# Transformer trunk with Winograd-form FFNs and forget-gate and differential attention

A Trainium2 kernel in Tile, and a series of changes to it. Each change is traced through the code, then its result is given.

The kernel runs two layers, each with an FFN, an attention mixer and a second FFN, over 512 tokens of width 1024 held in four `xs` tiles. Each FFN is cut into parts by `PARTS_OF`; a part runs seven block products per matrix (except the very first gate-up, which `first_part` multiplies directly) in the order of a string such as `STEADY`, and `done` combines the results or adds them to `xs`. Most weights arrive by DMA in raw tiles, are split into high and low `F32R` halves, and pass through the `G0` to `G4` ring, so each of their products is formed from three matmuls. The mixer interleaves projections, softmax, probability transposes and value products, with PSUM banks shared through tag `a` (three slots) and tag `b` (five slots). Dependencies between engines follow the order in which the code touches each tile, and a tile on a reused slot waits for the earlier tile's last access.

## The inputs

The reference program's inputs, by name, type and shape:

~~~text
x: float32 [1, 512, 1024]
ffn1_norm: float32 [2, 1024]
ffn1_w_gate_up: float32 [2, 1024, 5632]
ffn1_w_down: float32 [2, 2816, 1024]
mix_norm: float32 [2, 1024]
w_in: float32 [2, 1024, 3080]
forget_bias: float32 [2, 8]
lambda_q1: float32 [2, 64]
lambda_k1: float32 [2, 64]
lambda_q2: float32 [2, 64]
lambda_k2: float32 [2, 64]
diff_subln: float32 [2, 128]
w_out: float32 [2, 1024, 1024]
ffn2_norm: float32 [2, 1024]
ffn2_w_gate_up: float32 [2, 1024, 5632]
ffn2_w_down: float32 [2, 2816, 1024]
final_norm: float32 [1024]
~~~

## The kernel

This version passes the check below. Parts that the changes do not touch are left out, as marked.

~~~python
import math
from contextlib import ExitStack
import concourse.bass as bass
import concourse.tile as tile
from concourse import mybir
from concourse._compat import with_exitstack
F32 = mybir.dt.float32
F32R = mybir.dt.float32r
BF16 = mybir.dt.bfloat16
AF = mybir.ActivationFunctionType
ALU = mybir.AluOpType
AX = mybir.AxisListType
P = 128
S = 512
D = 1024
KT = D // P
KP = KT // 2
FF = 2816
DEPTH = 2
FOX_H = 8
DIFF_H = 4
NB = S // P
EPS = 1e-5
WARM = 10
V_BANKS = "aaab"
LAG = 1
LEAD = 70
TARGET = [128, 228, 280, 334, 380, 466, 478, 512, 520, 552, 564, 594, 612]
PARTS_OF = [(256, 512, 512, 512, 512, 512)] + [(512, 512, 256, 512, 512, 512)] * (2 * DEPTH - 1)
BLOCKS = ("11", "12", "21", "22")
B11, B21, B22, T1, T2, T3, T4 = range(7)
XFORM = {"1": B11, "2": B21, "3": B22, "4": T4, "5": T1, "6": T2, "7": T3}
STEADY = "1562734"
FIRST = "1256374"
def rf(t):
    return t.bitcast(F32)
@with_exitstack
def trunk(ctx, tc, xT, x, gains, gain_row, w_gu, w_dn, w_in, w_ff, w_out, fbias, lams, subln, consts, rope, out):
    nc = tc.nc
    act, dve, pool, pe, sp = nc.scalar, nc.vector, nc.gpsimd, nc.tensor, nc.sync
    const = ctx.enter_context(tc.tile_pool(name="const", bufs=1))
    sb = ctx.enter_context(tc.tile_pool(name="sb", bufs=1))
    sm = ctx.enter_context(tc.tile_pool(name="sm", bufs=4))
    ps = ctx.enter_context(tc.tile_pool(name="ps", bufs=1, space=bass.MemoryType.PSUM))
    dram = ctx.enter_context(tc.tile_pool(name="dram", bufs=2, space=bass.MemoryType.DRAM))
    turn = {}
    def nxt(key, n):
        i = turn.get(key, 0)
        turn[key] = i + 1
        return i % n
    def psum(tag, name=None):
        return ps.tile([P, S], F32, tag=tag, name=name or f"ps_{tag}", bufs=3 if tag == "a" else 5)
    def home(tag, shape, dt, name):
        return sb.tile(shape, dt, tag=tag, name=name, bufs=1)
    def t_tile(shape, dt, name, i=None):
        return home(f"t{nxt('t', 6) if i is None else i}", shape, dt, name)
    step = [1024]
    def split(src, hi, lo):
        act.copy(out=hi, in_=src)
        dve.tensor_tensor(out=lo, in0=src, in1=rf(hi), op=ALU.subtract)
        return hi, lo
    def split_w(src, hi, lo):
        w = min(step[0], src.shape[-1])
        for o in range(0, src.shape[-1], w):
            split(src[:, o:o + w], hi[:, o:o + w], lo[:, o:o + w])
        return hi, lo
    def ring_tile(tag, cols):
        g = home(tag, [P, 2, 1024], F32R, "wg")
        return g[:, 0, :cols], g[:, 1, :cols]
    def raw_tile(tag, cols, src):
        t = home(tag, [P, 1024], F32, "raw")
        w = min(step[0], cols)
        for o in range(0, cols, w):
            sp.dma_start(out=t[:, o:o + w], in_=src[:, o:o + w])
        return t[:, :cols]
    RING = ("G4", "G3", "G2", "G0", "G1")
    MIX = ("G1", "G2", "G0")
    stream = []
    busy = set()
    def forms(order, groups, cols, where, ring0):
        raw = {}
        keys = [(f, h) for f in order for h in range(groups)]
        if order == FIRST:
            keys[:2 * groups] = [(f, h) for h in range(groups) for f in order[:2]]
        seen = set()
        last = {"11": ("2", "6"), "12": ("3",), "22": ("4",), "5": ("5", "6"), "7": ("7",)}
        def get(b, h, must=True):
            if (b, h) in raw:
                return raw[b, h]
            tag = where(b, h)[0]
            if tag in busy:
                assert not must, (tag, b, h)
                return None
            busy.add(tag)
            if b in "57":
                one, two = {"5": ("21", "22"), "7": ("11", "21")}[b]
                t = raw_tile(tag, cols, where(one, h)[1])
                pool.dma_start(out=t, in_=where(two, h)[1], accum_op=ALU.add)
            else:
                t = raw_tile(tag, cols, where(b, h)[1])
            raw[b, h] = t
            return t
        uses = {"1": "11", "2": "12", "5": "5", "6": "5", "3": "12", "7": "7", "4": "22"}
        def make(f, h, tag):
            src = get(uses[f], h)
            if f == "6":
                src = get("11", h)
                dve.tensor_tensor(out=src, in0=get("5", h), in1=src, op=ALU.add)
            w = split_w(src, *ring_tile(tag, cols))
            seen.add((f, h))
            if f in "26" and ("2", h) in seen and ("6", h) in seen:
                dve.tensor_tensor(out=raw["12", h], in0=raw["12", h], in1=raw["11", h], op=ALU.add)
            for b, fs in last.items():
                if f in fs and all((g, h) in seen for g in fs):
                    busy.discard(where(b, h)[0])
            return w
        i = ring0
        for f, h in keys:
            tag = RING[i % 5]
            i += 1
            stream.append((tag, 9 if f in "57" else 6, lambda f=f, h=h: get(uses[f], h, False),
                           lambda f=f, h=h, tag=tag: make(f, h, tag)))
        return i
    def gu_units(n, c, order, i):
        groups = PARTS_OF[n][c] // 256
        base = sum(8 if w == 512 else 4 for w in PARTS_OF[n][:c])
# ... lines 127 to 130 left out
        return forms(order, groups, 1024, lambda b, h: (
            tags.get((b, h)), w_gu[n, base + BLOCKS.index(b) * groups + h] if b in BLOCKS else None), i)
    def dn_units(n, c, order, i):
        cols = PARTS_OF[n][c] // 256 * 512
        base = sum(PARTS_OF[n][:c]) // 256 * 4 * 512
        tags = {"11": "s2", "7": "R2", "22": "V0", "12": "V3", "5": "s0"}
        def where(b, h):
            src = None
            if b in BLOCKS:
                o = base + BLOCKS.index(b) * cols
                src = w_dn[n, o * P:(o + cols) * P].rearrange("(p s) -> p s", p=P)
            return tags.get(b), src
        return forms(order, 1, cols, where, i)
    def plain(src, raw_tag, tag):
        got = []
        def need():
            if not got and raw_tag not in busy:
                busy.add(raw_tag)
                got.append(raw_tile(raw_tag, 1024, src))
        def make():
            need()
            busy.discard(raw_tag)
            if tag is None:
                w = xt_[len_x.pop(0)]
                return split(got[0], w[:, 0:1024], w[:, 1024:2048])
            return split(got[0], *ring_tile(tag, 1024))
        return tag, 3, need, make
    NCH = len(PARTS_OF[0])
    PARTS = [("u", 0)]
    for c in range(1, NCH):
        PARTS += [("u", c), ("d", c - 1)]
    PARTS.append(("d", NCH - 1))
    def part_order(kind, c):
        return FIRST if (kind, c) == ("u", 0) else STEADY
    xt_ = [None] * KP
    len_x = list(range(KP)) * DEPTH
    OUT_K = (4, 5, 6, 7, 0, 1, 2)
    for n in range(2 * DEPTH):
        l = n // 2
        if n % 2 == 1:
            for i in range(24 + len(OUT_K)):
                k = OUT_K[i - 24] if i >= 24 else None
                tag = MIX[i % 3] if i < 24 else None if k >= 4 else MIX[(i - 28) % 3]
                stream.append(plain(w_in[l, i] if i < 24 else w_out[l, k], f"R{(i + 1) % 3}", tag))
        r = 0
        for kind, c in PARTS:
            if (n, kind, c) != (0, "u", 0):
                r = (gu_units if kind == "u" else dn_units)(n, c, part_order(kind, c), r)
    ready, running = [], []
    pos = [0]
    live = set()
    now = [None]
    def ensure(n):
        while len(ready) < n and pos[0] < len(stream):
            tag, _, _, make = stream[pos[0]]
            if tag in live:
                return
            pos[0] += 1
            if tag is not None:
                live.add(tag)
            ready.append((tag, make()))
            for i, (_, early, need, _) in enumerate(stream[pos[0]:pos[0] + 9]):
                if i < early and running:
                    need()
    def next_w(ahead=4, keep=False):
        live.discard(now[0])
        ensure(1 + ahead)
        tag, w = ready.pop(0)
        now[0] = None if keep else tag
        return w
    gains_sb = const.tile([P, 7, KT], F32, name="gains_sb")
    ngains = const.tile([P, 7, KT], F32, name="ngains")
    warm_in = const.tile([P, 5], BF16, name="warm_in")
    pool.memset(warm_in, 0.0)
    zero = const.tile([P, 1], F32, name="zero")
# ... lines 206 to 211 left out
    ident = const.tile([P, P], F32, name="ident")
    identb = const.tile([P, P], BF16, name="identb")
    maskw = const.tile([P, S], BF16, name="maskw")
    maskb = maskw[:, S - P:S]
    ones = const.tile([P, P], F32R, name="ones")
    eps_t = const.tile([P, 1], F32, name="eps_t")
    subln_sb = const.tile([P, DEPTH], F32, name="subln_sb")
    fb_sb = const.tile([P, DEPTH, NB, FOX_H], F32, name="fb_sb")
    pt3 = [const.tile([P, 256], F32R, name=f"pt3_{j}") for j in range(2)]
    xs = [const.tile([P, D], F32, name=f"x{t}") for t in range(NB)]
    def first_consts():
        sp.dma_start(out=ident, in_=consts[:, 0:P])
        stage = home("s2", [P, 1024], F32, "stage")
        sp.dma_start(out=stage[:, 0:3 * P], in_=consts[:, P:4 * P])
        pool.tensor_copy(out=ones, in_=stage[:, 2 * P:3 * P])
        pool.tensor_copy(out=identb, in_=ident)
        pool.memset(maskw[:, 0:S - P], 0.0)
        pool.tensor_copy(out=maskb, in_=stage[:, 0:P])
        pool.memset(eps_t, EPS)
        sp.dma_start(out=subln_sb, in_=subln)
        sp.dma_start(out=fb_sb, in_=fbias.partition_broadcast(P))
        for j in range(2):
            pool.memset(rf(pt3[j][:, 0:P]), 0.0)
    def refine(y, v, t):
        dve.tensor_tensor(out=t, in0=v, in1=y, op=ALU.mult)
        dve.tensor_tensor(out=t, in0=t, in1=y, op=ALU.mult)
        dve.tensor_scalar(out=t, in0=t, scalar1=-0.5, scalar2=1.5, op0=ALU.mult, op1=ALU.add)
        dve.tensor_tensor(out=y, in0=y, in1=t, op=ALU.mult)
    norm = {}
    def squares(half):
        if "ss" not in norm:
            norm["ss"] = sm.tile([P, NB], F32, tag="ss", name="ss", bufs=2)
        for t in (2 * half, 2 * half + 1):
            sq = home("s2", [P, 1024], F32, "sq")
            act.activation(out=sq, in_=xs[t], func=AF.Square, accum_out=norm["ss"][:, t:t + 1])
    def half_squares(ts, c):
        if "s2" not in norm:
            norm["s2"] = sm.tile([P, 2, NB], F32, tag="ss", name="ss2", bufs=2)
        for t in ts:
            sq = home("s2", [P, S], F32, "sq")
            act.activation(out=sq, in_=xs[t][:, c * S:(c + 1) * S], func=AF.Square,
                           accum_out=norm["s2"][:, c, t:t + 1])
    def rms(ss=None):
        st = sm.tile([P, 4, NB], F32, tag="nst", name="nst", bufs=2)
        v, t, rc, nr = [st[:, i] for i in range(4)]
        if "s2" in norm:
            s2, ss = norm.pop("s2"), v
            dve.tensor_tensor(out=v, in0=s2[:, 0], in1=s2[:, 1], op=ALU.add)
        dve.tensor_scalar(out=v, in0=norm.pop("ss") if ss is None else ss, scalar1=1.0 / D, scalar2=EPS,
                          op0=ALU.mult, op1=ALU.add)
        norm["root"] = act.activation(out=rc, in_=v, func=AF.Sqrt)
        dve.reciprocal(out=rc, in_=rc)
        refine(rc, v, t)
        dve.tensor_scalar(out=nr, in0=rc, scalar1=-1.0, scalar2=None, op0=ALU.mult)
        norm["rc"], norm["nr"] = rc, nr
    def turn_x(half, kp, tag=None):
        p = psum(tag or "ab"[nxt("turn", 2)], "ps_t")
        for e in range(2):
            for j in range(2):
                k = 2 * kp + e
                pe.transpose(p[:, e * 256 + j * P:e * 256 + (j + 1) * P],
                             xs[2 * half + j][:, k * P:(k + 1) * P], ident)
        return p.rearrange("p (e s) -> p e s", e=2)
    opened = set()
    def prep_plain(n, half, kp, src=None):
        src = turn_x(half, kp) if src is None else src
        if kp not in opened:
            opened.add(kp)
            xt_[kp] = home(f"XA{kp}", [P, 4 * S], F32R, f"XA{kp}")
        for e in range(2):
            g = gains_sb[:, n, 2 * kp + e:2 * kp + e + 1]
            o = e * S + half * 256
            hi, lo = xt_[kp][:, o:o + 256], xt_[kp][:, 2 * S + o:2 * S + o + 256]
# ... lines 285 to 287 left out
    def form_tiles(i, name):
        return home(f"XA{i}", [P, 2, 4, 256], F32R, name), home(f"XB{i}", [P, 2, 3, 256], F32R, name)
    def form(xf, f, ts):
        t, i = (xf[0], f) if f < 4 else (xf[1], f - 4)
        return t[:, 0, i, ts], t[:, 1, i, ts]
    def form_split(t, ws, i0, i1):
        split(ws, t[:, 0, i0:i1], t[:, 1, i0:i1])
# ... lines 295 to 313 left out
    def rest(w, b21):
        dve.scalar_tensor_tensor(out=w[:, 2], in0=w[:, 1], scalar=-1.0, in1=w[:, 0], op0=ALU.mult, op1=ALU.subtract)
        dve.scalar_tensor_tensor(out=w[:, 4], in0=w[:, 2], scalar=-1.0, in1=b21, op0=ALU.mult, op1=ALU.subtract)
    def mm3(p, lhs, rhs, start, stop, again=False):
        (lh, ll), (rh, rl) = lhs, rhs
        pe.matmul(p, lh, rh, start=start, stop=False, skip_group_check=again)
        pe.matmul(p, lh, rl, start=False, stop=False, skip_group_check=again)
        pe.matmul(p, ll, rh, start=False, stop=stop, skip_group_check=again)
# ... lines 322 to 335 left out
    def banks(tag, name):
        return [psum(tag, name) for p in range(2)]
    def gate_up(cols, c, order, after):
        units = cols // 256
        own = {}
        r = (4 + 4 * c) % 6
        spots = {nm: [(r + 2 * i + p) % 6 for p in range(2)] for i, nm in enumerate(("p1", "p5", "u2"))}
        tl = {nm: [None, None] for nm in spots}
        hs = [[None, None], [None, None]]
        pa = banks("b", "ps_c")
        def keep(nm, p, src):
            t = tl[nm][p] = t_tile([P, S], F32, nm, spots[nm][p])
            act.copy(out=t[:, 0:cols], in_=src[:, 0:cols])
        def done(q, p):
            rc, nr = norm.get("rc"), norm.get("nr")
            t1, t2 = p, 2 + p
            cs = slice(0, cols)
            def w(nm):
                return tl[nm][p][:, cs]
            if q == "1":
                keep("p1", p, pa[p])
            elif q == "5":
                keep("p5", p, own["c"][p])
            elif q == "6":
                keep("u2", p, pa[p])
            elif q == "2":
                dve.tensor_tensor(out=w("p1"), in0=own["b"][p][:, cs], in1=w("p1"), op=ALU.add)
                act.activation(out=w("p1"), in_=w("p1"), func=AF.Silu, scale=rc[:, t1:t1 + 1])
            elif q == "7":
                dve.tensor_tensor(out=w("p5"), in0=pa[p][:, cs], in1=w("p5"), op=ALU.add)
            elif q == "3":
                dve.tensor_tensor(out=w("u2"), in0=own["c"][p][:, cs], in1=w("u2"), op=ALU.add)
                norm["mark"] = act.activation(out=w("u2"), in_=w("u2"), func=AF.Silu, scale=rc[:, t2:t2 + 1])
            if q == "4":
                dve.scalar_tensor_tensor(out=w("p1"), in0=pa[p][:, cs], scalar=nr[:, t1:t1 + 1], in1=w("p1"),
                                         op0=ALU.mult, op1=ALU.mult)
                hs[0][p] = w("p1")
            if q == ("3" if order.index("3") > order.index("7") else "7"):
                dve.scalar_tensor_tensor(out=w("p5"), in0=w("p5"), scalar=nr[:, t2:t2 + 1], in1=w("u2"),
                                         op0=ALU.mult, op1=ALU.mult)
                hs[1][p] = w("p5")
        keys = [(q, h) for q in order for h in range(units)]
        if order == FIRST:
            keys[:2 * units] = [(q, h) for h in range(units) for q in order[:2]]
        for i, (q, h) in enumerate(keys):
            if q == "2":
                pp = own["b"] = own.get("b") or banks("b", "ps_2")
            elif q in "53":
                pp = own["c"] = own.get("c") or banks("a", "ps_5")
            else:
                pp = pa
            product(q, h, KP // units, cols, list(xt_), pp, done)
            for f in after.pop(i, ()):
                f()
        assert not after
        return hs
    def turn_h(cols, hs, where, yf):
        out_ = []
        for kp in range(cols // 256):
            def one(kp=kp):
                pj = [psum("ab"[j], "ps_t") for j in range(2)]
                for j in range(2):
                    for e in range(2):
                        for p in range(2):
                            o = (2 * kp + e) * P
                            pe.transpose(pj[j][:, e * 256 + p * P:e * 256 + (p + 1) * P], hs[j][p][:, o:o + P], ident)
                s1, s2 = [p.rearrange("p (e s) -> p e s", e=2) for p in pj]
                b = home(f"b{kp}", [P, 2, 256], F32, "hb")
                act.copy(out=b, in_=s1)
                w = home(f"w{kp}", [P, 5, 256], F32, "ws")
                act.copy(out=w[:, 0], in_=s2[:, 1])
                dve.tensor_tensor(out=w[:, 1], in0=b[:, 0], in1=s2[:, 0], op=ALU.subtract)
                dve.tensor_tensor(out=w[:, 3], in0=w[:, 0], in1=s2[:, 0], op=ALU.subtract)
                rest(w, b[:, 1])
                if where[kp][0] == "X":
                    f = form_tiles(where[kp][1], "hf")
                    parts = [(f[1], w[:, 2:5], 0, 3), (f[0], w[:, 0:2], 2, 4)]
                else:
                    t = home(where[kp], [P, 2, 7, 256], F32R, "hf")
                    f = t, t[:, :, 4:7]
                    parts = [(t, w, 2, 7)]
                yf.append(f)
                form_split(f[0], b, 0, 2)
                for p in parts:
                    form_split(*p)
            out_.append(one)
        return out_
    def down(order, after, yf, x_done):
        pa, own = banks("b", "ps_c"), {}
        kps = len(yf)
        def upd(t, half, src, scale):
            xc = xs[t][:, half * S:(half + 1) * S]
            dve.scalar_tensor_tensor(out=xc, in0=src, scalar=scale, in1=xc, op0=ALU.mult, op1=ALU.add)
        def done(q, p):
            t1, t2 = p, 2 + p
            if q == "1":
                upd(t1, 0, pa[p], 0.5)
            elif q == "5":
                upd(t2, 1, own["c"][p], -0.5)
            elif q == "6":
                upd(t2, 0, pa[p], 0.5)
            elif q == "2":
                upd(t1, 0, own["b"][p], 0.5)
            elif q == "7":
                upd(t2, 1, pa[p], -0.5)
            elif q == "3":
                upd(t2, 0, own["c"][p], 0.5)
            else:
                upd(t1, 1, pa[p], -0.5)
        for i, q in enumerate(order):
            if q == "2":
                pp = own["b"] = banks("b", "ps_2")
            elif q in "53":
                pp = own["c"] = own.get("c") or banks("a", "ps_5")
            else:
                pp = pa
            product(q, 0, kps, S, yf, pp, done)
            for f in after.pop(i, ()):
                f()
            x_done(q)
    def ffn(n, pieces, x_done, first=None):
        hs, yf = {}, {}
        def turned(c):
            yf[c] = []
            fs = turn_h(PARTS_OF[n][c], hs.pop(c), (("X", 2), ("X", 3)) if c == NCH - 1 else ("y0", "y1"), yf[c])
            return {1 + i: [f] for i, f in enumerate(fs)}
        for kind, c in PARTS:
            if (kind, c) == ("u", 0) and first:
                hs[c] = first()
            elif kind == "u":
                after = pieces if c == 0 else turned(c - 1)
                if c == 1 and first:
                    after = {2: after.pop(1), **pieces}
                hs[c] = gate_up(PARTS_OF[n][c], c, part_order(kind, c), after)
            else:
                after = turned(NCH - 1) if c == NCH - 2 else {}
                down(STEADY, after, yf.pop(c), x_done if c == NCH - 1 else lambda q: None)
    side = {}
    LENT = ("s0", "s1", "s2", "V0", "V1", "V2", "V3", "V4")
    def mixer_loads(l):
        rt = home("V4", [P, 2, S], F32, "rope")
        lt = t_tile([P, 7, 64], F32, "lt")
        tri_f = home("V1", [P, S], F32, "tri_f")
        side.update(rope=rt, lt=lt, tri_f=tri_f)
        with tc.issue_after(norm["mark"].ins):
            act.dma_start(out=rt, in_=rope)
            act.dma_start(out=lt[:, 0:4], in_=lams[l:l + 1].partition_broadcast(P))
            act.dma_start(out=lt[:, 6], in_=w_ff[l])
            act.dma_start(out=tri_f, in_=consts[:, 2 * P:2 * P + S])
    def mixer(l, n_next, mid):
# ... lines 486 to 496 left out
        PR = {3: 0, 2: 512, 1: 896, 0: 1152}
        def pr_tile(u, qb):
            w = (qb + 1) * P
            return pg[u % 2][:, PR[qb]:PR[qb] + w]
        def pm_tile():
            return pg[nxt("pm", 2)][:, 1280:1792]
        def pair():
            t = home(f"s{nxt('pair', 3)}", [P, 2, S], F32R, "pair")
            return t[:, 0], t[:, 1]
        ys = [home(f"y{i}", [P, 8, S], F32R, f"y{i}") for i in range(2)]
        bb = [home(f"b{i}", [P, S], F32, f"bb{i}") for i in range(2)]
        def y_pair(i):
            return ys[i // 4][:, i % 4], ys[i // 4][:, 4 + i % 4]
# ... lines 510 to 512 left out
        ls = sm.tile([P, 2], F32, tag="ls", name="ls", bufs=1)
        dve.tensor_reduce(out=ls, in_=lp, axis=AX.X, op=ALU.add)
        nlam = sm.tile([P, 1], F32, tag="nlam", name="nlam", bufs=1)
        sub_s = sm.tile([P, 1], F32, tag="sub_s", name="sub_s", bufs=1)
        dve.tensor_scalar(out=sub_s, in0=subln_sb[:, l:l + 1], scalar1=1.0 - lam_init, scalar2=None, op0=ALU.mult)
        HH = 2 * FOX_H
        wfs = sm.tile([P, KT, HH], F32R, tag="wfs", name="wfs", bufs=1)
        act.copy(out=wfs[:, :, 0:FOX_H], in_=wf)
        dve.tensor_tensor(out=wfs[:, :, FOX_H:HH], in0=wf, in1=rf(wfs[:, :, 0:FOX_H]), op=ALU.subtract)
        pool.tensor_copy(out=tri, in_=tri_f)
        nrm = {}
        def finish_norm():
            p = psum("b")
            pe.matmul(p, rf(ones), nrm.pop("dg"), start=True, stop=True)
            rb = nrm["rb"] = bb[0]
            act.copy(out=rb, in_=p)
            for i in range(2):
                dve.tensor_tensor(out=rope_t[i], in0=rope_t[i], in1=rb, op=ALU.mult)
            exl = sm.tile([P, 2], F32, tag="exl", name="exl", bufs=1)
            with tc.issue_after(norm["root"].ins):
                act.activation(out=exl, in_=ls, func=AF.Exp)
            dve.tensor_scalar(out=nlam, in0=exl[:, 1:2], scalar1=exl[:, 0:1], scalar2=-lam_init,
                              op0=ALU.subtract, op1=ALU.add)
        def diag():
            dg = t_tile([P, S], F32, "dg")
            for b in range(NB):
                db, r = dg[:, b * P:(b + 1) * P], norm["rc"][:, b:b + 1]
                if b < 2:
                    dve.tensor_scalar(out=db, in0=ident, scalar1=r, scalar2=None, op0=ALU.mult)
                else:
                    act.mul(out=db, in_=ident, mul=r)
            return dg
        def v_mm():
            pv = [psum(c) for c in V_BANKS]
            for b in range(4):
                wh, wl = next_w(2)
                for kk in range(2):
                    k = 2 * b + kk
                    sl = slice(kk * S, (kk + 1) * S)
                    xh, xl = xg[k]
                    for t in range(NB):
# ... lines 554 to 583 left out
        cum_d = dram.tile([FOX_H, S], F32, name="cum_d")
        def gates():
# ... lines 586 to 594 left out
            NZ = NB * FOX_H
# ... lines 596 to 629 left out
        SCALE = -0.125
# ... lines 631 to 668 left out
        def proj(name, first=False):
            res, wait = [], []
            for c in range(2):
                wh, wl = next_w(2 if name != ("f", 3) else 1 - c)
                p = psum("a")
                for k in range(KT):
                    sl = slice(k * P, (k + 1) * P)
                    mm3(p, (wh[:, sl], wl[:, sl]), xg[k], k == 0, k == KT - 1)
                    if wait and k == 3:
                        finish_norm()
                        evict(*wait.pop())
                    yield 3
                if first and c == 0:
                    nrm["dg"] = diag()
                    wait.append((name, c, p, res))
                else:
                    evict(name, c, p, res)
            qk[name] = res
        units = [("d", h) for h in range(DIFF_H)] + [("f", h) for h in range(FOX_H)]
        probs = [[] for _ in units]
        def scores(q1, kk, m, qb, masked):
            n = (qb + 1) * P
            w = max(n, 256)
            p = psum("b")
            lq = q1[m][:, qb * P:n]
            pe.matmul(p[:, 0:w], lq, kk[m][:, 0, 0:w], start=True, stop=False)
            pe.matmul(p[:, 0:w], lq, kk[m][:, 1, 0:w], start=False, stop=not masked)
            if masked:
                pe.matmul(p[:, qb * P:n], identb, maskb, start=False, stop=True)
            return p
        cbs = {}
        def softmax_step(u, qb):
            kind, h = units[u]
            n = (qb + 1) * P
            st = sm.tile([P, 6], F32, tag="st", name="st", bufs=6)
            if kind == "d":
                q1, kk = qk[("d", h)]
                pm = []
                for m in range(2):
                    p = scores(q1, kk, m, qb, False)
                    e = pr_tile(u, qb) if m == 0 else pm_tile()
                    dve.tensor_tensor_reduce(out=e[:, 0:n], in0=p[:, 0:n], in1=maskw[:, S - n:S], op0=ALU.add,
                                             op1=ALU.min, scale=1.0, scalar=3.0e38, accum_out=st[:, m:m + 1])
                    act.activation(out=e[:, 0:n], in_=e[:, 0:n], func=AF.Exp, scale=-1.0, bias=st[:, m:m + 1],
                                   accum_out=st[:, 2 + m:3 + m])
                    pm.append(e)
                dve.reciprocal(out=st[:, 4:6], in_=st[:, 2:4])
                dve.tensor_tensor(out=st[:, 5:6], in0=st[:, 5:6], in1=nlam, op=ALU.mult)
                act.mul(out=pm[1][:, 0:n], in_=pm[1][:, 0:n], mul=st[:, 5:6])
                dve.scalar_tensor_tensor(out=pm[0], in0=pm[0], scalar=st[:, 4:5], in1=pm[1][:, 0:n],
                                         op0=ALU.mult, op1=ALU.add)
                probs[u].append(pm[0])
            else:
                q1, kk = qk[("f", h // 2)]
                if qb == 0:
                    cbs[h] = rope_t[h % 2]
                    sp.dma_start(out=cbs[h], in_=cum_d[h:h + 1, :].partition_broadcast(P))
                p = scores(q1, kk, h % 2, qb, True)
                e = pr_tile(u, qb)
                dve.tensor_tensor_reduce(out=e, in0=p[:, 0:n], in1=cbs[h][:, 0:n], op0=ALU.add, op1=ALU.min,
                                         scale=1.0, scalar=3.0e38, accum_out=st[:, 0:1])
                act.activation(out=e, in_=e, func=AF.Exp, scale=-1.0, bias=st[:, 0:1], accum_out=st[:, 2:3])
                dve.reciprocal(out=st[:, 4:5], in_=st[:, 2:3])
                act.mul(out=e, in_=e, mul=st[:, 4:5])
                probs[u].append(e)
        pts = {}
        def trans_step(u, kb):
            w = S - kb * P
            p = psum("b")
            for qb in range(kb, NB):
                pe.transpose(p[:, (qb - kb) * P:(qb - kb + 1) * P], probs[u][qb][:, kb * P:(kb + 1) * P], ident)
            if kb == NB - 1:
                th, tl = pt3
                dst = slice(P, 2 * P)
                full = (th, tl, slice(256, S))
            else:
                th, tl = pair()
                dst = slice(0, w)
                full = (th[:, 0:w], tl[:, 0:w], slice(kb * P, S))
            act.copy(out=th[:, dst], in_=p[:, 0:w])
            dve.tensor_tensor(out=tl[:, dst], in0=p[:, 0:w], in1=rf(th[:, dst]), op=ALU.subtract)
            pts[(u, kb)] = full
        ov = {}
        ovt = [None] * 8
        vv = bb[1]
        po_ = {}
        fo = {}
        def split_o(i, u):
            oh, ol = y_pair(i)
            act.copy(out=oh, in_=u)
            dve.tensor_tensor(out=ol, in0=u, in1=rf(oh), op=ALU.subtract)
            ovt[i] = (oh, ol)
        def pv_step(u, kb):
            kind, h = units[u]
            if kb == 0:
                po_[u] = psum("b")
            po = po_[u]
            th, tl, cols = pts.pop((u, kb))
            hs = slice(h * P, (h + 1) * P)
            if kind == "d":
                vh, vl = vd[kb]
# ... lines 770 to 779 left out
            if kind == "d":
# ... lines 781 to 788 left out
                def stats():
                    pq = psum("b")
                    pe.matmul(pq[0:32], ones[:, 0:32], sh_, start=True, stop=False)
                    pe.matmul(pq[0:32], ones[:, 0:32], sl_, start=False, stop=True)
                    act.activation(out=vv[32 * h:32 * h + 32], in_=pq[0:32], func=AF.Identity, scale=1.0 / P,
                                   bias=eps_t[0:32])
                    if h == DIFF_H - 1:
                        diff_norm()
                later.append(stats)
            else:
                if h % 2 == 0:
                    fo["u"] = pm_tile()
                own = slice(64 * (h % 2), 64 * (h % 2) + 64)
                oth = slice(64 - 64 * (h % 2), P - 64 * (h % 2))
                t = t_tile([P, S], F32, "fot")
                act.copy(out=t[own], in_=po[oth])
                dve.tensor_tensor(out=fo["u"][own], in0=po[own], in1=t[own], op=ALU.add)
                if h % 2 == 1:
                    split_o(h // 2, fo["u"])
        later = []
        def diff_norm():
            v_d = dram.tile([DIFF_H, S], F32, name="v_d")
            ms_d = dram.tile([DIFF_H, S], F32, name="ms_d")
            for h in range(DIFF_H):
                sp.dma_start(out=v_d[h:h + 1, :], in_=vv[32 * h:32 * h + 1, :])
            nd = t_tile([64, 3, 32], F32, "nd")
            v, y, t = nd[:, 0], nd[:, 1], nd[:, 2]
            sp.dma_start(out=v, in_=v_d.rearrange("h (a b) -> (h a) b", b=32))
            act.activation(out=y, in_=v, func=AF.Sqrt)
            dve.reciprocal(out=y, in_=y)
            refine(y, v, t)
            sp.dma_start(out=ms_d.rearrange("h (a b) -> (h a) b", b=32), in_=y)
            def one(h):
                rbd = t_tile([P, S], F32, "rbd")
                sp.dma_start(out=rbd, in_=ms_d[h:h + 1, :].partition_broadcast(P))
                u = t_tile([P, S], F32, "ou")
                dve.scalar_tensor_tensor(out=u, in0=ov[h], scalar=sub_s, in1=rbd, op0=ALU.mult, op1=ALU.mult)
                split_o(4 + h, u)
            for h in range(DIFF_H):
                later.append(lambda h=h: one(h))
        wo = {}
        GROUPS = [(t, c) for t in range(2) for c in range(2)]
        def take_wo(k):
            if k not in wo:
                wo[k] = next_w(0, keep=True)
            return wo[k]
        def out_mm(p, g, half, k, first, last):
            (t, c), (wh, wl) = g, wo[k]
            ts = slice((2 * half + t) * P, (2 * half + t + 1) * P)
            oh, ol = ovt[k]
            sl = slice(c * S, (c + 1) * S)
            mm3(p, (oh[:, ts], ol[:, ts]), (wh[:, sl], wl[:, sl]), first, last)
        def out_add(p, g, half):
            t, c = g
            xc = xs[2 * half + t][:, c * S:(c + 1) * S]
            dve.tensor_tensor(out=xc, in0=p, in1=xc, op=ALU.add)
# ... lines 845 to 888 left out
        def run(g):
            for _ in g:
                pass
# ... lines 892 to 917 left out
        def fill_to(n):
            while done[0] < n:
                w = next(fill, None)
                if w is None:
                    return
                done[0] += w
# ... lines 924 to 927 left out
            def pace(j):
                a = target[min(u, len(target) - 1)]
                b = target[min(u + 1, len(target) - 1)]
                fill_to(a + (b - a) * (3 * i + j) / 12)
# ... lines 932 to 950 left out
    def tail(q):
        gr, st = last_.get("gr"), last_.get("st")
        def cols(c):
            return slice(c * S, (c + 1) * S)
        def sq(t, c):
            j = t_tile([P, S], F32, "sq")
            act.activation(out=j, in_=xs[t][:, cols(c)], func=AF.Square, accum_out=st[:, c, t:t + 1])
# ... lines 958 to 977 left out
        def early_half(t, c):
            sq(t, c)
            pool.tensor_tensor(out=xs[t][:, cols(c)], in0=xs[t][:, cols(c)], in1=gr[:, cols(c)], op=ALU.mult)
        if q == "1":
            gr = last_["gr"] = home("XA0", [P, D], F32, "gr")
            sp.dma_start(out=gr, in_=gain_row.partition_broadcast(P))
            last_["st"] = sm.tile([P, 5, NB], F32, tag="fst", name="fst", bufs=1)
            with tc.issue_after(norm["mark"].ins):
                act.activation(out=zero, in_=zero, func=AF.Sqrt)
            eps_z = last_["eps"] = sm.tile([P, 1], F32, tag="nlam", name="eps_z", bufs=1)
            dve.tensor_scalar(out=eps_z, in0=zero, scalar1=EPS, scalar2=None, op0=ALU.add)
        elif q == "7":
            for t in (0, 1):
                early_half(t, 0)
        elif q == "3":
            for t in (2, 3):
                early_half(t, 1)
            for t in (2, 3):
                sq(t, 0)
            finish(2, 1)
        elif q == "4":
            for t in (0, 1):
                sq(t, 1)
            finish(0, 0)
    held = []
    def to_next(prep, first, q):
        if q == "1":
            opened.clear()
            first()
        elif q == "2":
            half_squares((0, 1), 0)
        elif q == "7":
            for kp in (0, 1):
                prep(0, kp, None)
            half_squares((2, 3), 1)
        elif q == "3":
            held[:] = [turn_x(1, 2, "a"), turn_x(1, 3, "b")]
        elif q == "4":
            for kp in (0, 1):
                prep(1, kp, turn_x(1, kp, "b"))
            half_squares((2, 3), 0)
    def rest_of(prep):
        s1 = [turn_x(0, kp, "a") for kp in (2, 3)]
        for kp in (2, 3):
            prep(0, kp, s1[kp - 2])
    def second_rest(prep):
        for kp in (2, 3):
            prep(1, kp, held.pop(0))
    def sums():
        half_squares((0, 1), 1)
        rms()
    xf = home("y0", [P, KP, 2, S], F32, "xin")
    def load_xt(half, kp):
        hs = slice(half * 256, half * 256 + 256)
        sp.dma_start(out=xf[:, kp, :, hs], in_=xT[:, kp, :, hs])
    pool.tensor_scalar(out=ngains, in0=gains_sb, scalar1=-1.0, scalar2=None, op0=ALU.mult)
    FIRST_W = ("R2", "V0", "V1", "V2")
    busy.update(FIRST_W)
    w0 = []
    load_xt(0, 0)
    step[0] = 512
    w0.append(raw_tile(FIRST_W[0], 1024, w_gu[0, 0]))
# ... lines 1040 to 1043 left out
    for kp in range(KP):
        load_xt(1, kp)
    running.append(True)
    def first_part():
        g3 = home("y1", [P, KP, 3, 256], F32, "g3")
        w5 = [home(t, [P, 5, 256], F32, "ws") for t in ("w0", "w1", "G0", "G1")]
        pg = [psum("ab"[t // 2], "ps_g") for t in range(NB)]
        acc = t_tile([P, S], F32, "acc", 4)
        def gained(kp, e, half):
            if half == 0:
                return g3[:, kp, e]
            return g3[:, kp, 2] if e == 0 else w5[kp][:, 0]
        def part(half, kp):
            for e in range(2):
                act.activation(out=gained(kp, e, half), in_=xf[:, kp, e, half * 256:half * 256 + 256], func=AF.Copy,
                               scale=gains_sb[:, 0, 2 * kp + e:2 * kp + e + 1])
        def mms(half, kp):
            for e in range(2):
                for j in range(2):
                    pe.matmul(pg[2 * half + j], gained(kp, e, half)[:, j * P:(j + 1) * P],
                              w0[kp][:, e * S:(e + 1) * S], start=kp + e == 0, stop=kp == KP - 1 and e == 1)
        def square(half, kp):
            ts = slice(half * 256, half * 256 + 256)
            for e in range(2):
                k = 2 * kp + e
                sq = acc[:, ts] if k == 0 else t_tile([P, 256], F32, "sq", 2 + k % 2)
                act.activation(out=sq, in_=xf[:, kp, e, ts], func=AF.Square)
                if k:
                    dve.tensor_tensor(out=acc[:, ts], in0=acc[:, ts], in1=sq, op=ALU.add)
        def half_forms(kp):
            xt_[kp] = form_tiles(kp, f"xf{kp}")
            form_split(xt_[kp][0], g3[:, kp, 0:2], 0, 2)
        def other_forms(kp):
            w, b12 = w5[kp], g3[:, kp, 2]
            dve.tensor_tensor(out=w[:, 1], in0=g3[:, kp, 0], in1=b12, op=ALU.subtract)
            dve.tensor_tensor(out=w[:, 3], in0=w[:, 0], in1=b12, op=ALU.subtract)
            rest(w, g3[:, kp, 1])
            form_split(xt_[kp][0], w[:, 0:2], 2, 4)
            form_split(xt_[kp][1], w[:, 2:5], 0, 3)
# ... lines 1083 to 1113 left out
        for t in range(NB):
            h = hs[t // 2][t % 2]
            dve.scalar_tensor_tensor(out=h, in0=pg[t][:, 256:512], scalar=rc[:, t:t + 1], in1=h,
                                     op0=ALU.mult, op1=ALU.mult)
        for kp in (2, 3):
            other_forms(kp)
        return hs
    def load_x():
        for t in range(NB):
            sp.dma_start(out=xs[t], in_=x[t * P:(t + 1) * P, :])
    pieces = {4: [load_x]}
    for l in range(DEPTH):
        n = 3 * l + 1
        plain_ = lambda half, kp, src, n=n: prep_plain(n, half, kp, src)
        forms_ = lambda half, kp, src, n=n: prep_forms(n + 1, half, kp, src)
        nforms_ = lambda half, kp, src, n=n: prep_forms(n + 2, half, kp, src)
        ffn(2 * l, pieces, lambda q, l=l: to_next(plain_, lambda: mixer_loads(l), q), None if l else first_part)
        second_rest(plain_)
        def mid():
            rest_of(plain_)
            sums()
        mixer(l, n + 1, mid)
        pieces = {0: [lambda: [forms_(1, kp, None) for kp in (0, 1)]],
                  1: [lambda: [forms_(1, kp, None) for kp in (2, 3)], lambda: squares(1), rms]}
        if l < DEPTH - 1:
            ffn(2 * l + 1, pieces, lambda q: to_next(nforms_, lambda: None, q))
            pieces = {0: [lambda f=nforms_: rest_of(f)], 1: [lambda f=nforms_: second_rest(f), sums]}
        else:
            ffn(2 * l + 1, pieces, tail)
# ... lines 1143 to 1153 left out
def kernel(**inp):
# ... lines 1155 to 1159 left out
    def by_k(w):
        *b, K, N = w.shape
        w = w.reshape(*b, K // P, P, N // P, P)
        nb = len(b)
        return w.transpose(*range(nb), nb + 2, nb + 1, nb, nb + 3)
# ... lines 1165 to 1169 left out
    def blocks(w, cols):
        w = w.reshape(-1, 2, P, 2, cols)
        return [w[:, e, :, c] for c in range(2) for e in range(2)]
# ... lines 1173 to 1199 left out
    def v_blocks(w):
        return w.reshape(DEPTH, 4, 2, P, 512).transpose(0, 1, 3, 2, 4).reshape(DEPTH, 4, P, 1024)
    def qk_blocks(q, k):
        b = np.stack([by_k(q), by_k(k)], 2)
        return b.reshape(DEPTH, 8, P, 1024)
# ... lines 1205 to 1209 left out
    arrays["fbias"] = con(np.tile(a["forget_bias"][:, None, :], (1, NB, 1)))
# ... lines 1211 to 1214 left out
    aps = [nc.dram_tensor(n, v.shape, mybir.dt.from_np(v.dtype), kind="ExternalInput").ap()
           for n, v in arrays.items()]
    aps.append(nc.dram_tensor("out", (S, D), F32, kind="ExternalOutput").ap())
# ... lines 1218 to 1223 left out
~~~

## The check

Each version is built for the chip and then run in the instruction-level simulator with its race detector on. The run must end, and the outputs must be finite and agree with the reference within bounds. A version can fail by a data race (a PSUM bank conflict among them), a semaphore race, a deadlock, NaN or inf, wrong values, a read of memory that it has not written, or a refusal by the build. The simulator fills memory that was never written with NaN and refuses most reads of bytes that still belong to an earlier tile. Tile gives a tile its slot at its first write; tiles of one tag take their slots in the order in which the code first writes them, while other ready work may be reordered; a deadlock over slots is found when the kernel is built.

## Change 1, to the kernel above

This one passes the check and is taken as given; a later change starts from it.

~~~diff
--- before.py
+++ after.py
@@ -25,7 +25,7 @@
 V_BANKS = "aaab"
 LAG = 1
 LEAD = 70
-TARGET = [128, 228, 280, 334, 380, 466, 478, 512, 520, 552, 564, 594, 612]
+TARGET = [128, 238, 290, 344, 393, 490, 497, 522, 525, 552, 560, 590, 604, 616]
 PARTS_OF = [(256, 512, 512, 512, 512, 512)] + [(512, 512, 256, 512, 512, 512)] * (2 * DEPTH - 1)
 BLOCKS = ("11", "12", "21", "22")
 B11, B21, B22, T1, T2, T3, T4 = range(7)
@@ -244,22 +244,12 @@
         for t in (2 * half, 2 * half + 1):
             sq = home("s2", [P, 1024], F32, "sq")
             act.activation(out=sq, in_=xs[t], func=AF.Square, accum_out=norm["ss"][:, t:t + 1])
-    def half_squares(ts, c):
-        if "s2" not in norm:
-            norm["s2"] = sm.tile([P, 2, NB], F32, tag="ss", name="ss2", bufs=2)
-        for t in ts:
-            sq = home("s2", [P, S], F32, "sq")
-            act.activation(out=sq, in_=xs[t][:, c * S:(c + 1) * S], func=AF.Square,
-                           accum_out=norm["s2"][:, c, t:t + 1])
     def rms(ss=None):
         st = sm.tile([P, 4, NB], F32, tag="nst", name="nst", bufs=2)
         v, t, rc, nr = [st[:, i] for i in range(4)]
-        if "s2" in norm:
-            s2, ss = norm.pop("s2"), v
-            dve.tensor_tensor(out=v, in0=s2[:, 0], in1=s2[:, 1], op=ALU.add)
         dve.tensor_scalar(out=v, in0=norm.pop("ss") if ss is None else ss, scalar1=1.0 / D, scalar2=EPS,
                           op0=ALU.mult, op1=ALU.add)
-        norm["root"] = act.activation(out=rc, in_=v, func=AF.Sqrt)
+        act.activation(out=rc, in_=v, func=AF.Sqrt)
         dve.reciprocal(out=rc, in_=rc)
         refine(rc, v, t)
         dve.tensor_scalar(out=nr, in0=rc, scalar1=-1.0, scalar2=None, op0=ALU.mult)
@@ -529,8 +519,7 @@
             for i in range(2):
                 dve.tensor_tensor(out=rope_t[i], in0=rope_t[i], in1=rb, op=ALU.mult)
             exl = sm.tile([P, 2], F32, tag="exl", name="exl", bufs=1)
-            with tc.issue_after(norm["root"].ins):
-                act.activation(out=exl, in_=ls, func=AF.Exp)
+            act.activation(out=exl, in_=ls, func=AF.Exp)
             dve.tensor_scalar(out=nlam, in0=exl[:, 1:2], scalar1=exl[:, 0:1], scalar2=-lam_init,
                               op0=ALU.subtract, op1=ALU.add)
         def diag():
@@ -1004,18 +993,14 @@
         if q == "1":
             opened.clear()
             first()
-        elif q == "2":
-            half_squares((0, 1), 0)
         elif q == "7":
             for kp in (0, 1):
                 prep(0, kp, None)
-            half_squares((2, 3), 1)
         elif q == "3":
             held[:] = [turn_x(1, 2, "a"), turn_x(1, 3, "b")]
         elif q == "4":
             for kp in (0, 1):
                 prep(1, kp, turn_x(1, kp, "b"))
-            half_squares((2, 3), 0)
     def rest_of(prep):
         s1 = [turn_x(0, kp, "a") for kp in (2, 3)]
         for kp in (2, 3):
@@ -1024,7 +1009,8 @@
         for kp in (2, 3):
             prep(1, kp, held.pop(0))
     def sums():
-        half_squares((0, 1), 1)
+        squares(0)
+        squares(1)
         rms()
     xf = home("y0", [P, KP, 2, S], F32, "xin")
     def load_xt(half, kp):
~~~

## Change 2, on top of change 1

~~~diff
--- before.py
+++ after.py
@@ -686,6 +686,17 @@
                 pe.matmul(p[:, qb * P:n], identb, maskb, start=False, stop=True)
             return p
         cbs = {}
+        sums_ = {}
+        rs_d = dram.tile([FOX_H, S], F32, name="rs_d")
+        rb_h = [t[:, 1792:2048] for t in pg]
+        def row_sums(h, p):
+            pe.transpose(p, sums_.pop(h), ident)
+            rr = t_tile([P, S], F32, "rr")
+            dve.reciprocal(out=rr[0:NB, 0:P], in_=p)
+            pool.dma_start(out=rs_d[h].rearrange("(q p) -> q p", p=P), in_=rr[0:NB, 0:P])
+            own = slice(64 * (h % 2), 64 * (h % 2) + 64)
+            for c in range(2):
+                pool.dma_start(out=rb_h[c][own], in_=rs_d[h:h + 1, c * 256:c * 256 + 256].partition_broadcast(64))
         def softmax_step(u, qb):
             kind, h = units[u]
             n = (qb + 1) * P
@@ -716,9 +727,10 @@
                 e = pr_tile(u, qb)
                 dve.tensor_tensor_reduce(out=e, in0=p[:, 0:n], in1=cbs[h][:, 0:n], op0=ALU.add, op1=ALU.min,
                                          scale=1.0, scalar=3.0e38, accum_out=st[:, 0:1])
-                act.activation(out=e, in_=e, func=AF.Exp, scale=-1.0, bias=st[:, 0:1], accum_out=st[:, 2:3])
-                dve.reciprocal(out=st[:, 4:5], in_=st[:, 2:3])
-                act.mul(out=e, in_=e, mul=st[:, 4:5])
+                if qb == 0:
+                    sums_[h] = sm.tile([P, NB], F32, tag="fsum", name="fsum", bufs=2)
+                act.activation(out=e, in_=e, func=AF.Exp, scale=-1.0, bias=st[:, 0:1],
+                               accum_out=sums_[h][:, qb:qb + 1])
                 probs[u].append(e)
         pts = {}
         def trans_step(u, kb):
@@ -793,6 +805,9 @@
                 act.copy(out=t[own], in_=po[oth])
                 dve.tensor_tensor(out=fo["u"][own], in0=po[own], in1=t[own], op=ALU.add)
                 if h % 2 == 1:
+                    for c in range(2):
+                        uc = fo["u"][:, c * 256:c * 256 + 256]
+                        dve.tensor_tensor(out=uc, in0=uc, in1=rb_h[c], op=ALU.mult)
                     split_o(h // 2, fo["u"])
         later = []
         def diff_norm():
~~~

The change leaves the forget heads' probabilities unnormalised, keeps their row sums in `sums_`, defines `row_sums` to spread the reciprocals, and multiplies the head outputs by `rb_h` in `pv_step`. Two things are to be checked: whether both halves of `rb_h` hold the current pair's reciprocals when `pv_step` reads them, and whether each `fsum` tile's slot is free when a later head first writes its own.

`rb_h = [t[:, 1792:2048] for t in pg]` names columns 1792 to 2047 of the two `pg` tiles. The printed accessors stop short of them: `pr_tile` covers 0 to 1279 and `pm_tile` covers 1280 to 1791. The strip is to be filled by `pool.dma_start(out=rb_h[c][own], ...)` inside `row_sums`. That name is new in this diff, which holds its definition and no call, so neither the transpose, the reciprocal nor the DMAs are ever traced.

The first odd forget head, `h = 1`, still reaches `dve.tensor_tensor(out=uc, in0=uc, in1=rb_h[c], op=ALU.mult)` in `pv_step`. At `c = 0` it reads 256 columns of `pg[0]` that were never written through that tile, so the bytes belong to whatever used the memory before. On a chip the multiply would take those stale values.

The `fsum` tag has two slots for eight heads. Each tile takes four `accum_out` writes and no read, since `sums_.pop(h)` sits in the uncalled function. Its slot frees after the fourth write, so that place holds.

Verdict: it reads memory that it has not written, or goes out of bounds.

Result: the version read memory that it had not written, or went out of bounds.

~~~text
RuntimeError: Attempt to read data for sbuf tensor pg0_2798 (id: 334) accessed memory that's potentially conflicting with
  - wg_2647 (line 54, id: 321)
~~~

## Change 3, to the kernel above

~~~diff
--- before.py
+++ after.py
@@ -7,6 +7,7 @@
 F32 = mybir.dt.float32
 F32R = mybir.dt.float32r
 BF16 = mybir.dt.bfloat16
+I32 = mybir.dt.int32
 AF = mybir.ActivationFunctionType
 ALU = mybir.AluOpType
 AX = mybir.AxisListType
@@ -232,11 +233,16 @@
         sp.dma_start(out=fb_sb, in_=fbias.partition_broadcast(P))
         for j in range(2):
             pool.memset(rf(pt3[j][:, 0:P]), 0.0)
-    def refine(y, v, t):
-        dve.tensor_tensor(out=t, in0=v, in1=y, op=ALU.mult)
-        dve.tensor_tensor(out=t, in0=t, in1=y, op=ALU.mult)
-        dve.tensor_scalar(out=t, in0=t, scalar1=-0.5, scalar2=1.5, op0=ALU.mult, op1=ALU.add)
-        dve.tensor_tensor(out=y, in0=y, in1=t, op=ALU.mult)
+    def inv_root(y, v, t, h):
+        ti, yi = t.bitcast(I32), y.bitcast(I32)
+        dve.tensor_scalar(out=ti, in0=v.bitcast(I32), scalar1=1, scalar2=None, op0=ALU.logical_shift_right)
+        dve.tensor_scalar(out=yi, in0=ti, scalar1=-1.0, scalar2=float(0x5F3759DF), op0=ALU.mult, op1=ALU.add)
+        pool.tensor_scalar(out=h, in0=v, scalar1=-0.5, scalar2=None, op0=ALU.mult)
+        for _ in range(3):
+            pool.tensor_tensor(out=t, in0=y, in1=y, op=ALU.mult)
+            pool.tensor_tensor(out=t, in0=t, in1=h, op=ALU.mult)
+            pool.tensor_scalar(out=t, in0=t, scalar1=1.5, scalar2=None, op0=ALU.add)
+            pool.tensor_tensor(out=y, in0=y, in1=t, op=ALU.mult)
     norm = {}
     def squares(half):
         if "ss" not in norm:
@@ -259,10 +265,8 @@
             dve.tensor_tensor(out=v, in0=s2[:, 0], in1=s2[:, 1], op=ALU.add)
         dve.tensor_scalar(out=v, in0=norm.pop("ss") if ss is None else ss, scalar1=1.0 / D, scalar2=EPS,
                           op0=ALU.mult, op1=ALU.add)
-        norm["root"] = act.activation(out=rc, in_=v, func=AF.Sqrt)
-        dve.reciprocal(out=rc, in_=rc)
-        refine(rc, v, t)
-        dve.tensor_scalar(out=nr, in0=rc, scalar1=-1.0, scalar2=None, op0=ALU.mult)
+        inv_root(rc, v, t, nr)
+        pool.tensor_scalar(out=nr, in0=rc, scalar1=-1.0, scalar2=None, op0=ALU.mult)
         norm["rc"], norm["nr"] = rc, nr
     def turn_x(half, kp, tag=None):
         p = psum(tag or "ab"[nxt("turn", 2)], "ps_t")
@@ -529,8 +533,7 @@
             for i in range(2):
                 dve.tensor_tensor(out=rope_t[i], in0=rope_t[i], in1=rb, op=ALU.mult)
             exl = sm.tile([P, 2], F32, tag="exl", name="exl", bufs=1)
-            with tc.issue_after(norm["root"].ins):
-                act.activation(out=exl, in_=ls, func=AF.Exp)
+            act.activation(out=exl, in_=ls, func=AF.Exp)
             dve.tensor_scalar(out=nlam, in0=exl[:, 1:2], scalar1=exl[:, 0:1], scalar2=-lam_init,
                               op0=ALU.subtract, op1=ALU.add)
         def diag():
@@ -811,12 +814,10 @@
             ms_d = dram.tile([DIFF_H, S], F32, name="ms_d")
             for h in range(DIFF_H):
                 sp.dma_start(out=v_d[h:h + 1, :], in_=vv[32 * h:32 * h + 1, :])
-            nd = t_tile([64, 3, 32], F32, "nd")
-            v, y, t = nd[:, 0], nd[:, 1], nd[:, 2]
+            nd = t_tile([64, 4, 32], F32, "nd")
+            v, y, t, h_ = [nd[:, i] for i in range(4)]
             sp.dma_start(out=v, in_=v_d.rearrange("h (a b) -> (h a) b", b=32))
-            act.activation(out=y, in_=v, func=AF.Sqrt)
-            dve.reciprocal(out=y, in_=y)
-            refine(y, v, t)
+            inv_root(y, v, t, h_)
             sp.dma_start(out=ms_d.rearrange("h (a b) -> (h a) b", b=32), in_=y)
             def one(h):
                 rbd = t_tile([P, S], F32, "rbd")
~~~

The change replaces the `Sqrt` activation, reciprocal and `refine` with `inv_root`, an integer-seeded Newton iteration mostly on `pool`, and drops the `norm["root"]` ordering. Two things are to be checked: whether the int32 shift and multiply-add on `ti` and `yi` give a seed that three steps bring within bounds, and whether `nr`, lent as `h` in `rms`, is overwritten only after its last read there.

The Trainium skill's page on DVE scalar operands states that logical shifts are exact on the 32-bit lane, so `ti` is exact. The multiply-add is arithmetic, which the skill's VectorE page says runs in fp32, exact only below 2^24. For `v` near 1, `ti` is about 5.3e8, spaced 32; `0x5F3759DF` is spaced 128; the result, near 1.06e9, is spaced 64. Rounding stays under 150 counts against 2^23 per binade, below 2e-5, beside the seed's own 3.5 percent. Each step forms y(1.5 - 0.5vy²) and turns an error e into about 1.5e²: 1.8e-3, 5e-6, then fp32 rounding. `EPS` keeps `v` positive.

In `rms`, `nr` is read as `h` three times, by `pool.tensor_tensor(out=t, in0=t, in1=h, op=ALU.mult)`. The third read feeds `t`, which feeds `y`, which is `rc`; the write of `nr` reads `rc`. The data chain alone puts the overwrite last.

`exl` reads only `ls`, so the dropped edge carried no data. The larger `nd` takes 512 bytes per partition of a 2048-byte `t` slot.

Verdict: it passes the check.

Result: the version passed the check.

## Change 4, to the kernel above

~~~diff
--- before.py
+++ after.py
@@ -1004,18 +1004,14 @@
         if q == "1":
             opened.clear()
             first()
-        elif q == "2":
-            half_squares((0, 1), 0)
-        elif q == "7":
+        elif q == "6":
             for kp in (0, 1):
                 prep(0, kp, None)
-            half_squares((2, 3), 1)
         elif q == "3":
             held[:] = [turn_x(1, 2, "a"), turn_x(1, 3, "b")]
         elif q == "4":
             for kp in (0, 1):
                 prep(1, kp, turn_x(1, kp, "b"))
-            half_squares((2, 3), 0)
     def rest_of(prep):
         s1 = [turn_x(0, kp, "a") for kp in (2, 3)]
         for kp in (2, 3):
@@ -1024,7 +1020,8 @@
         for kp in (2, 3):
             prep(1, kp, held.pop(0))
     def sums():
-        half_squares((0, 1), 1)
+        squares(0)
+        squares(1)
         rms()
     xf = home("y0", [P, KP, 2, S], F32, "xin")
     def load_xt(half, kp):
~~~

The change drops the `half_squares` calls, computes whole-row `squares` in `sums`, and moves `prep(0, kp, None)` in `to_next` from product `"7"` to `"6"`. Two things are to be checked: whether `down` has made every update to columns `0:S` of `xs[0]` and `xs[1]` before that `prep` transposes them, and whether the `s2` slot is free when `squares` writes it in `sums`.

`down` runs `STEADY = "1562734"` and calls `x_done(q)` after each product. Its `done` adds to columns `0:S` of `xs[0]` and `xs[1]` twice: `upd(t1, 0, pa[p], 0.5)` for `"1"` and `upd(t1, 0, own["b"][p], 0.5)` for `"2"`. `prep(0, kp, None)` with `kp` 0 and 1 makes `turn_x` transpose blocks `k` 0 to 3 of those two tiles, which are columns 0 to 511.

Product `"6"` stands third and `"2"` fourth. When `to_next` sees `"6"`, of those two updates only that of `"1"` has been traced. Dependencies follow code order, so the transposes read the sum without `"2"`, whose update then waits behind them as a write after a read. `rest_of` takes only `kp` 2 and 3 for this half, so these blocks are not transposed again for the mixer. The mixer gets tokens 0 to 255, features 0 to 511, short of one product.

`home("s2", ...)` has one slot, so `squares` waits for the earlier tile's last access. `sums` follows all of `down`, so its statistics use complete rows and cannot mend the stale `xt_` values.

Verdict: it gives wrong values.

Result: the version gave wrong values.

~~~text
output 0 (1, 512, 1024): relative error 8.323e-01 (under 2e-2 is asked for); farthest at (0, 205, 1011): -12.40770435333252 for 30.43745994567871
~~~

## Change 5, on top of change 3

~~~diff
--- before.py
+++ after.py
@@ -233,6 +233,11 @@
         sp.dma_start(out=fb_sb, in_=fbias.partition_broadcast(P))
         for j in range(2):
             pool.memset(rf(pt3[j][:, 0:P]), 0.0)
+    def refine(y, v, t):
+        dve.tensor_tensor(out=t, in0=v, in1=y, op=ALU.mult)
+        dve.tensor_tensor(out=t, in0=t, in1=y, op=ALU.mult)
+        dve.tensor_scalar(out=t, in0=t, scalar1=-0.5, scalar2=1.5, op0=ALU.mult, op1=ALU.add)
+        dve.tensor_tensor(out=y, in0=y, in1=t, op=ALU.mult)
     def inv_root(y, v, t, h):
         ti, yi = t.bitcast(I32), y.bitcast(I32)
         dve.tensor_scalar(out=ti, in0=v.bitcast(I32), scalar1=1, scalar2=None, op0=ALU.logical_shift_right)
@@ -257,7 +262,7 @@
             sq = home("s2", [P, S], F32, "sq")
             act.activation(out=sq, in_=xs[t][:, c * S:(c + 1) * S], func=AF.Square,
                            accum_out=norm["s2"][:, c, t:t + 1])
-    def rms(ss=None):
+    def rms(ss=None, newton=False):
         st = sm.tile([P, 4, NB], F32, tag="nst", name="nst", bufs=2)
         v, t, rc, nr = [st[:, i] for i in range(4)]
         if "s2" in norm:
@@ -265,8 +270,13 @@
             dve.tensor_tensor(out=v, in0=s2[:, 0], in1=s2[:, 1], op=ALU.add)
         dve.tensor_scalar(out=v, in0=norm.pop("ss") if ss is None else ss, scalar1=1.0 / D, scalar2=EPS,
                           op0=ALU.mult, op1=ALU.add)
-        inv_root(rc, v, t, nr)
-        pool.tensor_scalar(out=nr, in0=rc, scalar1=-1.0, scalar2=None, op0=ALU.mult)
+        if not newton:
+            act.activation(out=rc, in_=v, func=AF.Sqrt)
+            dve.reciprocal(out=rc, in_=rc)
+            refine(rc, v, t)
+        else:
+            inv_root(rc, v, t, nr)
+        (pool if newton else dve).tensor_scalar(out=nr, in0=rc, scalar1=-1.0, scalar2=None, op0=ALU.mult)
         norm["rc"], norm["nr"] = rc, nr
     def turn_x(half, kp, tag=None):
         p = psum(tag or "ab"[nxt("turn", 2)], "ps_t")
@@ -1024,9 +1034,9 @@
     def second_rest(prep):
         for kp in (2, 3):
             prep(1, kp, held.pop(0))
-    def sums():
+    def sums(newton=False):
         half_squares((0, 1), 1)
-        rms()
+        rms(newton=newton)
     xf = home("y0", [P, KP, 2, S], F32, "xin")
     def load_xt(half, kp):
         hs = slice(half * 256, half * 256 + 256)
@@ -1132,7 +1142,7 @@
         second_rest(plain_)
         def mid():
             rest_of(plain_)
-            sums()
+            sums(True)
         mixer(l, n + 1, mid)
         pieces = {0: [lambda: [forms_(1, kp, None) for kp in (0, 1)]],
                   1: [lambda: [forms_(1, kp, None) for kp in (2, 3)], lambda: squares(1), rms]}
~~~

The change restores `refine` and the `Sqrt` path as the default in `rms`, and keeps `inv_root` there only for `sums(True)` in `mid`. Two things are to be checked: whether both branches of `rms` leave complete `rc` and `nr` for every caller's readers, and whether the `Sqrt` and later `Exp` activations are right in any order the scheduler may choose without `norm["root"]`.

`v`, `t`, `rc` and `nr` are four disjoint slices of one `nst` tile. By default `Sqrt` writes `rc` from `v`, `dve.reciprocal` inverts it in place, and `refine` uses `t` as scratch and leaves y(1.5 - 0.5vy²) in `rc`. With `newton`, `inv_root` borrows `nr` as `h` and ends by writing `rc`. On either branch the last `tensor_scalar` reads the finished `rc` and writes all of `nr`, on `pool` or `dve`, before `norm["rc"], norm["nr"] = rc, nr`. Bare `rms` and `sums()` take the default; only `mid` passes `True`. `diag` fetches `rc` and the `done` of `gate_up` fetches both from `norm`, and they depend on these writes.

`Sqrt` reads `v` and writes `rc`; `act.activation(out=exl, in_=ls, func=AF.Exp)` reads `ls` and writes `exl`. They share no bytes, so either order gives the same numbers. The Trainium skill's ScalarE page states that the compiler back end puts a table load before every activation that needs one, so order affects the load count and not the values. The version it starts from had already dropped both the setting and the use of `norm["root"]`, so no lookup is left dangling.

Verdict: it passes the check.

Result: the version passed the check.
